# A change to a kernel

A Trainium2 kernel in Tile. Each change is traced through the code before it is run; then its result is given, and at the end why.

## The inputs

From the reference program:

~~~python
D_MODEL = 1024
BATCH = 1
SEQ = 512
DEPTH = 1
DEC_BATCH = 1
DEC_SEQ = 32
PAST_LEN = 128
CHUNK = 64
PLE_DIM = 256
M_HEADS = 4
M_INNER = 2 * D_MODEL
M_HD = M_INNER // M_HEADS
CONV_W = 4
H_EXPAND = 128
H_WIDTH = D_MODEL
H_HEADS = H_WIDTH // H_EXPAND
IN_SIZES = (M_INNER, M_INNER, M_INNER, M_HEADS, M_HEADS, H_WIDTH, H_WIDTH, H_WIDTH, H_WIDTH, D_MODEL, D_MODEL)
N_IN = 3 * M_INNER + 2 * M_HEADS + 4 * H_WIDTH + 2 * D_MODEL
EPS = 1e-6
kernel_name = 'mlstm_hgrn2_gated_stream_step'
_drawn_inputs = setup_inputs
def setup_inputs(seed: int = 0) -> dict:
    key = jax.random.key(seed)
    ks = jax.random.split(key, 32)
    nrm = lambda k, s, sc: jax.random.normal(k, s, jnp.float32) * sc
    return {
        'x_prompt': nrm(ks[0], (BATCH, SEQ, D_MODEL), 1.0),
        'x_sample': nrm(ks[1], (DEC_BATCH, DEC_SEQ, D_MODEL), 1.0),
        'state_conv': nrm(ks[2], (DEPTH, DEC_BATCH, CONV_W - 1, M_INNER), 1.0),
        'state_mlstm_C': nrm(ks[3], (DEPTH, DEC_BATCH, M_HEADS, M_HD, M_HD), 0.05),
        'state_mlstm_n': nrm(ks[4], (DEPTH, DEC_BATCH, M_HEADS, M_HD), 0.05),
        'state_mlstm_m': nrm(ks[5], (DEPTH, DEC_BATCH, M_HEADS), 1.0),
        'state_hgrn': nrm(ks[6], (DEPTH, DEC_BATCH, H_HEADS, H_EXPAND, H_EXPAND), 0.1),
        'p_prompt': nrm(ks[7], (DEPTH, BATCH, SEQ, PLE_DIM), 1.0),
        'p_sample': nrm(ks[8], (DEPTH, DEC_BATCH, DEC_SEQ, PLE_DIM), 1.0),
        'norm_g': 1.0 + nrm(ks[9], (DEPTH, D_MODEL), 0.1),
        'w_in': nrm(ks[10], (DEPTH, D_MODEL, N_IN), D_MODEL ** -0.5),
        'b_ig': nrm(ks[11], (DEPTH, M_HEADS), 0.1),
        'b_fg': jnp.linspace(3.0, 6.0, M_HEADS)[None, :] + nrm(ks[12], (DEPTH, M_HEADS), 0.1),
        'conv_w': nrm(ks[13], (DEPTH, CONV_W, M_INNER), CONV_W ** -0.5),
        'conv_b': nrm(ks[14], (DEPTH, M_INNER), 0.02),
        'w_qm': nrm(ks[15], (DEPTH, M_HEADS, M_HD, M_HD), M_HD ** -0.5),
        'w_km': nrm(ks[16], (DEPTH, M_HEADS, M_HD, M_HD), M_HD ** -0.5),
        'mnorm_g': 1.0 + nrm(ks[17], (DEPTH, M_INNER), 0.1),
        'm_skip': 1.0 + nrm(ks[18], (DEPTH, M_INNER), 0.1),
        'w_brm': nrm(ks[19], (DEPTH, M_INNER, D_MODEL), M_INNER ** -0.5),
        'hgrn_lb': nrm(ks[20], (DEPTH + 1, H_WIDTH), 0.1),
        'hnorm_g': 1.0 + nrm(ks[21], (DEPTH, H_WIDTH), 0.1),
        'w_brh': nrm(ks[22], (DEPTH, H_WIDTH, D_MODEL), H_WIDTH ** -0.5),
        'w_out': nrm(ks[23], (DEPTH, D_MODEL, D_MODEL), D_MODEL ** -0.5),
        'w_ple': nrm(ks[24], (DEPTH, PLE_DIM, D_MODEL), PLE_DIM ** -0.5),
        'w_pg': nrm(ks[25], (DEPTH, D_MODEL, D_MODEL), D_MODEL ** -0.5),
        'final_g': 1.0 + nrm(ks[26], (D_MODEL,), 0.1),
    }
def setup_inputs(seed=0):
    import zlib
    import numpy as np
    out = dict(_drawn_inputs(seed))
    spreads = {}
    factors = {'state_hgrn': 8.0, 'm_skip': 3.442}
    for name, (base, spread) in spreads.items():
        noise = np.random.default_rng([zlib.crc32(name.encode()), seed]).standard_normal(out[name].shape)
        drawn = base * np.exp(spread * noise) if base else spread * noise
        out[name] = __import__('jax').numpy.asarray(drawn.astype(out[name].dtype))
    for name, factor in factors.items():
        out[name] = (out[name] * factor).astype(out[name].dtype)
    return out
~~~

## The kernel

This version passes the check below. Parts that the changes do not touch are left out, as marked.

~~~python
from contextlib import ExitStack, nullcontext
import numpy as np
import concourse.bass as bass
import concourse.tile as tile
from concourse import mybir
from concourse._compat import with_exitstack
F32 = mybir.dt.float32
F32R = mybir.dt.float32r
I32 = mybir.dt.int32
U8 = mybir.dt.uint8
AF = mybir.ActivationFunctionType
ALU = mybir.AluOpType
AX = mybir.AxisListType
P = 128
D = 1024
KD = D // P
# ... lines 17 to 20 left out
MH = 4
HD = 512
# ... lines 23 to 25 left out
VW = HD + 4
# ... lines 27 to 31 left out
GAP = 20
# ... lines 33 to 37 left out
WP = 512
# ... lines 39 to 43 left out
GW = 64
# ... lines 45 to 49 left out
EARLY = 16
# ... lines 51 to 59 left out
def hybrid_step(ctx: ExitStack, tc: tile.TileContext, a, o):
    nc = tc.nc
    V, S, G, PE = nc.vector, nc.scalar, nc.gpsimd, nc.tensor
    cp = ctx.enter_context(tc.tile_pool(name="cp", bufs=1))
    wp = ctx.enter_context(tc.tile_pool(name="wp", bufs=NPIECE))
    xp = ctx.enter_context(tc.tile_pool(name="xp", bufs=KD // 2))
    sp = ctx.enter_context(tc.tile_pool(name="sp", bufs=NSLOT))
    tp = ctx.enter_context(tc.tile_pool(name="tp", bufs=2))
    pa = ctx.enter_context(tc.tile_pool(name="pa", bufs=2, space=bass.MemoryType.PSUM))
    dr = ctx.enter_context(tc.tile_pool(name="dr", bufs=1, space=bass.MemoryType.DRAM))
    pd = ctx.enter_context(tc.tile_pool(name="pd", bufs=4, space=bass.MemoryType.PSUM))
    def slot(name, dt=F32):
        return sp.tile([P, SLOT], dt, tag="s", name=name)
    def eslot(name, dt=F32):
        return sp.tile([P, SLOT], dt, tag="e", name=name, bufs=NEVAC)
    def small(name, shape, dt=F32, bufs=2, tag=None):
        return tp.tile(shape, dt, tag=tag or name, name=name, bufs=bufs)
    def two(ap):
        return ap.rearrange("p (a b) -> p a b", a=2)
    def phalves(name):
        return [pd.tile([P, 512], F32, tag="h", name=f"{name}{b}") for b in range(2)]
    def half(b):
        return slice(b * TH, (b + 1) * TH)
    def paux(name):
        return pa.tile([P, 2, 512], F32, tag="a", name=name)
# ... lines 85 to 97 left out
        raw = wp.tile([P, WP], F32, tag="wr", name=name, bufs=NRAW)
# ... lines 99 to 101 left out
    def split_piece(raw, name, cols=WP, chunk=WP, eng=V):
        hi = wp.tile([P, WP], F32R, tag="wh", name=name + "h")
        lo = wp.tile([P, WP], F32R, tag="wl", name=name + "l")
        for c in range(0, cols, chunk):
            c = slice(c, min(c + chunk, cols))
            high = S.copy(hi[:, c], raw[:, c])
            low = eng.tensor_tensor(lo[:, c], raw[:, c], hi[:, c].bitcast(F32), ALU.subtract)
        made[name] = high, low
        return hi, lo
    def weight(src, name, cols=1024, eng=V, chunk=WP):
        raws = [(raw_piece(src[:, c : min(c + WP, cols)], f"{name}r{c}"), min(WP, cols - c)) for c in range(0, cols, WP)]
        return [split_piece(r, f"{name}{i}", n, chunk, eng) for i, (r, n) in enumerate(raws)]
# ... lines 114 to 146 left out
        for _ in range(iters):
# ... lines 148 to 168 left out
    ident = cp.tile([P, P], F32, name="ident")
# ... lines 170 to 235 left out
    uo = cp.tile([P, 16, 2, 3], F32, name="uo")
    ya_d = dr.tile([KD, P, T], F32, name="ya_d")
    ya = []
    st8 = [dict(ub=[], cc=[], cs=[], vt=[], z=[]) for _ in range(MH)]
# ... lines 240 to 254 left out
    def xf_sums(k):
        ring = f"x{int(k in (1, 2))}"
        h = xp.tile([P, 4, TH], F32R, tag=ring, name=f"xfh{k}")
        l = xp.tile([P, 4, TH], F32R, tag=ring, name=f"xfl{k}")
        u = cp.tile([P, T], F32, tag="lm", name=f"xu{k}")
        x11, x12 = u[:, one], u[:, other]
        x21, x22 = (tp.tile([P, TH], F32, tag="half", name=f"xv{k}{b}", bufs=3) for b in range(2))
        (h1, l1), (h2, l2) = ([t.bitcast(F32) for t in xs[i]] for i in (k, k + KD // 2))
        V.tensor_tensor(u, h1, l1, ALU.add)
        for b, t in enumerate((x21, x22)):
            V.tensor_tensor(t, h2[:, half(b)], l2[:, half(b)], ALU.add)
        V.tensor_tensor(x11, x11, x12, ALU.subtract)
        V.tensor_tensor(x12, x22, x12, ALU.subtract)
        V.tensor_tensor(x22, x11, x22, ALU.add)
        V.tensor_tensor(x21, x22, x21, ALU.subtract)
        S.copy(h[:, :2], two(u))
        V.tensor_tensor(l[:, :2], two(u), h[:, :2].bitcast(F32), ALU.subtract)
        S.copy(h[:, 2], x21)
        V.tensor_tensor(l[:, 2], x21, h[:, 2].bitcast(F32), ALU.subtract)
        S.mul(h[:, 3], x22, -1.0)
        V.scalar_tensor_tensor(l[:, 3], x22, -1.0, h[:, 3].bitcast(F32), ALU.mult, ALU.subtract)
        return h, l
    xf = [None] * (KD // 2)
    w_in = a["w_in"]
    class One:
# ... lines 280 to 284 left out
        def blocks(self, times):
            return [
                (
                    times[i],
                    [(self.unit, i // 2)] if i % 2 == 0 else [],
                    self.prepare(i // 2) if i % 2 == 0 else None,
                    self.run(i),
# ... lines 292 to 295 left out
        def prepare(self, i):
            def make(raw):
                if i == 0:
                    self.w = []
                self.w.append(split_piece(raw[self.unit, i], f"wi{self.unit}{i}"))
            return make
        def run(self, i):
            def go():
                if i == 0:
                    self.ps = phalves(f"d{self.unit}")
                halves = (slice(0, self.cut), slice(self.cut, T))
                for k in (2 * i, 2 * i + 1):
                    xh, xl = (self.src or xs)[k]
                    for j, (x, xx) in enumerate(((0, xh), (0, xl), (1, xh))):
                        for b, c in enumerate(halves):
                            PE.matmul(
                                self.ps[b][:, : c.stop - c.start],
                                part(self.w, k * P, P, x),
                                xx[:, c],
                                start=(k == 0 and j == 0),
                                stop=(k == KD - 1 and j == 2),
                            )
                    if k == KD - 1:
                        self.then(self.ps)
                    yield
            return go
    def plain(t):
        return t, tuple(((t[:, b * TH : (b + 1) * TH], slice(0, TH)),) for b in range(2))
    class Two:
# ... lines 325 to 331 stand in the diff
                t = self.sum_tile(name)
                nc.sync.dma_start(t, w_in[b][:, :WP])
                G.dma_start(t, w_in[u][:, i * WP : (i + 1) * WP], accum_op=ALU.add)
        def sum_tile(self, name):
            self.sums[name] = wp.tile([P, WP], F32, tag="wu", name=f"w{name}{self.unit}", bufs=NSUM)
            return self.sums[name]
        def blocks(self, times):
            a, b = self.unit, self.other
            k = self.keys
            s1 = [] if self.early else [(b, 0), (b, 1)]
            if not self.grows:
                return [
                    (times[0], [(a, 0)], self.make("a11"), self.run("a11", 0, True, self.after1), []),
                    (times[1], s1, self.make("s2"), self.run("s2", 0, False, self.after6), []),
                    (times[2], [(a, 1)], self.make("a12"), self.run("a12", 1, True, self.after2), []),
                    (times[3], [], self.make("s3"), self.run("s3", 0, False, self.after7), []),
                    (times[4], [], self.make("s1"), self.run("s1", 1, True, self.after5), []),
                    (times[5], [], self.make("a22"), self.run("a22", 0, False, self.after4), [k[1]]),
                    (times[6], [], self.make("s4"), self.run("s4", 1, False, self.after3), [k[0]]),
                ]
            return [
                (times[0], [(a, 0)], self.make("a11"), self.run("a11", 0, True, self.after1), []),
                (times[1], [(a, 1)], self.make("a12"), self.run("a12", 1, True, self.after2), []),
                (times[2], [], None, self.run("s1", 1, True, self.after5), []),
                (times[3], s1, self.make("s1", "s2"), self.run("s2", 0, False, self.after6), []),
                (times[4], [], self.make("s3"), self.run("s3", 0, False, self.after7), []),
                (times[5], [(b, 1)] if self.early else [], self.make("a22"), self.run("a22", 0, False, self.after4), [k[1]]),
                (times[6], [], self.make("s4"), self.run("s4", 1, False, self.after3), [k[0]]),
            ]
        def make(self, *forms):
            def go(raw):
                with tc.high_priority() if self.apart or self.urgent else nullcontext():
# ... lines 364 to 367 left out
        def form(self, form, raw):
# ... lines 369 to 372 left out
            if form == ("s1" if self.grows else "s2") and not self.early:
                add(self.sum_tile("s1"), raw[b, 0], raw[b, 1])
            if form == "s2":
                q["s2"] = q["s4"] = q["s1"] if self.grows else self.sum_tile("s2")
                add(q["s2"], q["s1"], raw[a, 0])
            if form == "s3" and not self.early:
# ... lines 379 to 381 left out
            if self.early and form == "s2" and not self.alone:
                G.dma_start(q["s4"], w_in[a][:, WP : 2 * WP], accum_op=ALU.add)
            elif form == "s2" if self.grows else form in ("s2", "a12") and "s2" in self.w and "a12" in self.w:
                add(q["s4"], q["s4"], raw[a, 1])
        def moving(self, form, k):
# ... lines 387 to 391 left out
            return tuple(x[:, n] for x in xf[k])
        def run(self, form, half, start, after):
            def go():
                if form == "a11":
                    self.ps = phalves(f"d{self.unit}")
                    self.tiles = [d() for d in self.dests]
                ps = self.ps[half][:, :TH]
                wh, wl = self.w[form]
                for k in range(KD // 2):
                    xh, xl = self.moving(form, k)
                    c = slice(k * P, (k + 1) * P)
                    for j, (ww, xx) in enumerate(((wh, xh), (wh, xl), (wl, xh))):
                        end = k == KD // 2 - 1 and j == 2
                        PE.matmul(
                            ps, ww[:, c], xx, start=(start and k == 0 and j == 0), stop=end,
                            skip_group_check=not start,
                        )
                    if k == 1:
                        yield
                after(ps)
                yield
            return go
        def keep(self, name, ps):
            t = tp.tile([P, TH], F32, tag="half", name=f"{name}{self.unit}", bufs=3)
            with tc.high_priority():
                self.kept = S.copy(t, ps)
# ... lines 418 to 448 left out
    def pair(what, f, unit, dest, then, early=False):
        return Two(
            [((what, f + i), unit + i, lambda f=f + i: dest(f), lambda t, f=f + i: then(f, t)) for i in range(2)],
            early,
        )
    ALONE, HEAD, NEXT, PAIR = (0, 1, 2, 3), (0, 3, 1, 6, 5, 9, 11), (0, 3, 5, 6, 8, 9, 11), (0, 1, 5, 4, 6, 9, 10)
    class Pump:
        def __init__(self, todo):
            self.done, self.when, self.behind, self.pairs, self.limit, self.todo = 0, {}, None, None, None, todo
            order, base = [], 0
            for n, e in enumerate(todo):
                last = todo[n - 1] if n else None
                if isinstance(e, One):
                    times, length = ALONE, 4
# ... lines 463 to 469 stand in the diff
            first = self.ids = [x[1:3] for x in sorted(order, key=lambda x: x[:3])]
            self.begins = [(first.index((n, 0)) - LEAD, e) for n, e in enumerate(todo) if isinstance(e, Two) and e.early]
            if todo[-1].__class__ is Two:
                todo[-1].alone = True
            self.order = [b for *_, b in sorted(order, key=lambda x: x[:3])]
            for i, b in enumerate(self.order):
                for key in b[4]:
                    self.when[key] = 2 * (i + 1)
# ... lines 478 to 480 left out
        def prepare(self, upto):
            while self.made < min(upto, self.limit or len(self.order)):
                b = self.order[self.made]
                while self.begins and self.begins[0][0] <= self.made:
                    self.begins.pop(0)[1].begin()
                if b[1]:
                    need = self.loads.index(b[1][-1]) + 1
                    for u, i in self.loads[self.loaded : need + RAWAHEAD]:
                        self.raw[u, i] = raw_piece(w_in[u][:, i * WP : (i + 1) * WP], f"wi{u}r{i}")
                    self.loaded = max(self.loaded, min(need + RAWAHEAD, len(self.loads)))
                if b[2]:
                    after = self.pairs if isinstance(self.todo[self.ids[self.made][0]], Two) and self.pairs else self.behind
                    with tc.issue_after(after.ins) if after is not None else nullcontext():
                        b[2](self.raw)
                self.made += 1
        def steps(self):
            for i, b in enumerate(self.order):
                self.prepare(i + 1 + AHEAD)
                yield from b[3]()
        def clear(self, n):
            while True:
                i = (self.done + n) // 2
                begun = {x for x, _ in self.ids[:i]} & {x for x, _ in self.ids[i:]}
                if (self.done + n) % 2 == 0 and len(begun) < 2:
                    return n
                n += 1
        def to(self, n):
            while self.done < n:
                next(self.rest, None)
                self.done += 1
        def run(self, chain):
            for n in chain:
                self.to(self.done + n)
        def end(self):
            for _ in self.rest:
                pass
    def conv_first(ft, ub):
        G.tensor_copy(uo[:, ft, 0, :], ub[:, 547:550])
        G.tensor_copy(uo[:, ft, 1, :], ub[:, 32:35])
# ... lines 520 to 527 left out
    def conv_silu(ft, cv):
        c = slot(f"c{ft}")
        S.activation(c[:, :NS], cv[:, :NS], AF.Silu)
        S.activation(c[:, NS:T], cv[:, 35:547], AF.Silu)
# ... lines 532 to 541 left out
    def fill(h):
        def value(f, t):
            st8[h]["vt"][f] = t
        def gate(f, t):
            act = S.activation(t[:, :T], t[:, :T], AF.Silu)
            st8[h]["z"][f] = (t, act)
# ... lines 548 to 566 left out
        todo = []
# ... lines 568 to 578 left out
    def stage_gates(fg, ig):
        ct = tp.tile([P, T + NS], F32, tag="bc", name="rst")
        rst = ct[:MH, :T]
        ct = tp.tile([P, T + NS], F32, tag="bc", name="d0")
        d0 = ct[:MH, :T]
        S.activation(fg, fg, AF.Identity, bias=gv[:, 1:2])
# ... lines 585 to 588 left out
        S.activation(e, e, AF.Ln, bias=1.0)
# ... lines 590 to 616 left out
        S.activation(em, em, AF.Exp, scale=-1.0)
# ... lines 618 to 622 left out
        nm_d = dr.tile([MH, T + NS], F32, name="nm_d")
# ... lines 624 to 635 left out
    def stage_cols(rr, wl, em, r3s):
        pc = paux("cols")
        srcs = [(rr[i], b) for i in range(NB) for b in range(NB - i)] + [(wl, b) for b in range(NB)] + [(em, b) for b in range(NB)]
        for i, (r, b) in enumerate(srcs):
            PE.transpose(pc[:, 0, 4 * i : 4 * i + 4], r[:, NS + b * P : NS + (b + 1) * P], ident[:MH, :MH])
        for i, r in enumerate(r3s):
            PE.transpose(pc[: 3 * NS, 1, 4 * i : 4 * i + 4], r, ident[:MH, :MH])
        col = cp.tile([P, 18, MH], F32, name="col")
        V.tensor_copy(col.rearrange("p a b -> p (a b)"), pc[:, 0, :72])
        cols = cp.tile([3 * NS, 3, MH], F32, name="cols")
        V.tensor_copy(cols.rearrange("p a b -> p (a b)"), pc[: 3 * NS, 1, :12])
        combo = {}
        for i in range(NB):
            for b in range(NB - i):
                combo[(b, b + i)] = len(combo)
        return col, cols, combo
    def decay_rows(h):
        bc = tp.tile([P, T + NS], F32, tag="bc", name=f"bc{h}")
        nc.sync.dma_start(bc, nm_d[h : h + 1, :].to_broadcast([P, T + NS]))
        return bc
    def stage_decay(h, bc=None, after=None):
        bc = bc or decay_rows(h)
        d01 = [slot(f"dm{h}0"), slot(f"dm{h}1")]
        d2 = slot(f"dm{h}2")
        dj = [d01[0][:, 0:512], d01[1][:, 0:384], d2[:, 0:256], d2[:, 256:384]]
        ds = d2[: 3 * NS, 384 : 384 + NS]
        for j in range(NB):
            V.tensor_tensor(dj[j][:, :P], bc[:, NS + j * P : NS + (j + 1) * P], cmask, ALU.add)
        V.tensor_tensor(ds, bc[: 3 * NS, :NS], cmask3, ALU.add)
        for j in range(NB):
            for i in range(j, NB):
                d = dj[j][:, (i - j) * P : (i - j + 1) * P]
                src = d if i == j else bc[:, NS + i * P : NS + (i + 1) * P]
                with tc.issue_after(after.ins) if after is not None else nullcontext():
                    S.activation(d, src, AF.Exp, bias=col[:, combo[(j, i)], h : h + 1])
        decayed = S.activation(ds, ds, AF.Exp, bias=cols[:, 0, h : h + 1])
        wi = cp.tile([P, NS], F32, name=f"wi{h}")
        G.tensor_copy(wi, bc[:, T : T + NS])
        st8[h].update(dj=dj, ds=ds, wi=wi, decayed=decayed)
    def triple(src, name, after=None):
        t = small(name, [P, KH, 3, NS], bufs=1)
        for f in range(KH):
            with tc.issue_after(after.ins) if after is not None else nullcontext():
                last = G.tensor_copy(t[:, f], src[f][:, :NS].rearrange("p (o t) -> p o t", o=1).to_broadcast([P, 3, NS]))
        return t.rearrange("p f o t -> p f (o t)"), last
    def stage_k(h):
        cs = st8[h]["cs"]
        kf, ks = [], []
        for u in range(2):
            w = st8[h].pop(f"wk{u}", None) or weight(a["w_km"][h, u], f"wk{h}{u}", eng=V if h else G)
            for f in range(2):
                acc = dense(w, f * P, 256, P, cs, f"k{h}{u}{f}")
                t = eslot(f"kf{h}{u}{f}")
                for b in range(2):
                    read = S.mul(t[:, half(b)], acc[b], HD**-0.5)
                if u == 0:
                    first = read
                kf.append(t)
                kh, kl = slot(f"kh{h}{u}{f}", F32R), slot(f"kl{h}{u}{f}", F32R)
                n = NP - P if h else NP
                S.copy(kh[:, :n], t[:, NS : NS + n])
                V.tensor_tensor(kl[:, :n], t[:, NS : NS + n], kh[:, :n].bitcast(F32), ALU.subtract)
                ks.append((kh, kl))
        ksm, copied = triple(kf, "ksm")
        st8[h].update(kf=kf, ks=ks, ksm=ksm, copied=copied)
        return first
    def stage_q(h, u):
        t = st8[h]
        if u == 0:
            t.update(qs=[], qf=small("qf", [P, KH * NS]), qw=small("qw", [P, KH, NS]))
            if h:
                t["qx"] = small("qx", [P, KH, P], bufs=1, tag="kws")
        with tc.high_priority() if u and not h else nullcontext():
            w = t.pop("wq", None) or weight(a["w_qm"][h, u], f"wq{h}{u}")
        for f in range(2):
            acc = dense(w, f * P, 256, P, t["cs"], f"q{h}{u}{f}")
            i = u * 2 + f
            qh, ql = [eslot(f"q{n}{h}{i}", F32R) for n in "hl"] if h else pair_tile(f"q{i}", 1)
            S.copy(t["qf"][:, i * NS : (i + 1) * NS], acc[0][:, :NS])
            for b in range(2):
                with tc.high_priority():
                    read = S.copy(qh[:, half(b)], acc[b])
                    low = V.tensor_tensor(ql[:, half(b)], acc[b], qh[:, half(b)].bitcast(F32), ALU.subtract)
            if h:
                S.copy(t["qx"][:, i], acc[1][:, TH - P :])
            t["qs"].append((qh, ql))
        if u and h:
            with tc.issue_after(read.ins):
                S.activation(small("silu", [1, 2]), ident[:1, :2], AF.Silu)
        t["read"] = read
        return low
    def stage_scores(h):
# ... lines 728 to 733 left out
        for j in range(NB):
            pn = paux(f"sc{h}{j}")
# ... lines 736 to 756 left out
            with tc.high_priority():
                S.copy(sh, dj[j])
                low = V.tensor_tensor(sl, dj[j], sh.bitcast(F32), ALU.subtract)
            st.append((sh, sl))
        pn = paux(f"scs{h}")
# ... lines 762 to 773 left out
        st8[h].update(st=st, dss=dss)
        return low
    def memory(h, f, kw, vv, pool=paux, after=None):
        pn = pool(f"C{h}{f}")
        pn = pn if isinstance(pn, list) else [pn[:, 0], pn[:, 1]]
# ... lines 779 to 812 left out
    def mchain(h, pump):
        t = st8[h]
        kf, ksm, wi = t["kf"], t["ksm"], t["wi"]
        kw = []
        for b in range(NB):
            yield 4 if h else 1
            pt = paux(f"kt{h}{b}")
            for f in range(KH):
                PE.transpose(pt[:, 0, f * P : (f + 1) * P], kf[f][:, NS + b * P : NS + (b + 1) * P], ident)
            kh, kl = slot(f"kwh{h}{b}", F32R), slot(f"kwl{h}{b}", F32R)
            wc = col[:, 10 + b, h : h + 1]
# ... lines 824 to 827 left out
        yield 4 if h else 2
        pt = paux(f"kts{h}")
        for f in range(KH):
            PE.transpose(pt[: 3 * NS, 0, f * P : (f + 1) * P], ksm[:, f], ident)
        kws = small("kws", [3 * NS, HD], F32R, bufs=1)
        wc = cols[:, 1, h : h + 1]
        with tc.high_priority():
            S.mul(kws, pt[: 3 * NS, 0, :], wc)
            lo = slice(2 * NS, 3 * NS)
            low = V.scalar_tensor_tensor(kws[lo], pt[lo, 0, :], wc[lo], kws[lo].bitcast(F32), ALU.mult, ALU.subtract)
        c0 = [eslot(f"c0{h}{f}") for f in range(KH)]
        for f in range(KH):
            t["c0"] = nc.sync.dma_start(c0[f][:, :VW], a["C0"][h, f])
        if h == 0:
            vv, vs = t["vv"], t["vs"]
        else:
            yield max(0, max(pump.when["v", f] for f in range(KH)) - pump.done)
            vt = t["vt"]
            vv = []
            for b in range(NB):
                yield 1
                pt = paux(f"vt{h}{b}")
                for f in range(KH):
                    PE.transpose(pt[:, 0, f * P : (f + 1) * P], vt[f][:, NS + b * P : NS + (b + 1) * P], ident)
# ... lines 852 to 861 left out
                vv.append((vh, vl))
            yield 1
            pt = paux(f"vts{h}")
            vsm, copied = triple(vt, "vsm", t["copied"])
            for f in range(KH):
                PE.transpose(pt[: 3 * NS, 0, f * P : (f + 1) * P], vsm[:, f], ident)
            vs = small("vs", [3 * NS, VW], F32R, bufs=1)
            with tc.high_priority():
                S.copy(vs[:, :HD], pt[: 3 * NS, 0, :])
            G.tensor_copy(vs[:, HD:VW], vone)
            lo = slice(NS, 2 * NS)
            with tc.high_priority():
                low = V.tensor_tensor(vs[lo, :HD], pt[lo, 0, :], vs[lo, :HD].bitcast(F32), ALU.subtract)
        yield 3
        def new_memory(f, g):
            pn = pd.tile([P, 512], F32, tag="h", name=f"Cs{h}{f}{g}")
            v = slice(g * VH, (g + 1) * VH)
            PE.matmul(pn[:, :VH], kws[:, f * P : (f + 1) * P], vs[:, v], start=True, stop=True)
            with tc.high_priority():
                V.scalar_tensor_tensor(c0[f][:, v], c0[f][:, v], wi[:, NS - 1 : NS], pn[:, :VH], ALU.mult, ALU.add)
            if g:
                nc.sync.dma_start(o["Cs"][h, f], c0[f][:, :VW])
        parts = [(f, g) for f in range(KH) for g in range(2)]
        st, dss, qw = (t[k] for k in ("st", "dss", "qw"))
        def sample():
            pn = paux(f"nm{h}{NB}")
            for g in range(2):
                v = slice(g * VH, (g + 1) * VH)
                for f in range(KH):
                    PE.matmul(pn[f * NS : (f + 1) * NS, g, :VH], qw[:, f], c0[f][:, v], start=True, stop=f > 0)
                PE.matmul(pn[:NS, g, :VH], dss, vs[:, v], start=False, stop=True)
            ysm = eslot(f"y{h}{NB}")
            with tc.high_priority():
                first = S.copy(two(ysm[:, :VW]), pn[:, :, :VH])
                for f in range(1, KH):
                    last = V.tensor_tensor(
                        two(ysm[:NS, :VW]), pn[f * NS : (f + 1) * NS, :, :VH], two(ysm[:NS, :VW]), ALU.add
                    )
            return ysm, first, last
        if h < MH - 1:
            ysm, read, last = sample()
            if h == 0:
                with tc.issue_after(last.ins):
                    for k in (1, 2):
                        xf[k] = xf_sums(k)
            yield 1 if h else 2
        if h == MH - 1:
            for b in range(NB):
                for i in range(2):
                    nc.sync.dma_start(kv_d[b, i, :, :HD], kw[b][i][:, :HD].bitcast(F32))
                    nc.sync.dma_start(kv_d[NB + b, i, :, :VW], vv[b][i][:, :VW].bitcast(F32))
        else:
            for f in range(KH):
                for _ in memory(h, f, kw, vv, after=read):
                    pass
                new_memory(*parts.pop(0))
        stt = small("stat", [P, NB + 1, 2])
        den = small("den", [P, NB + 1])
        emc = small("emc", [P, NB + 1])
# ... lines 921 to 923 left out
        V.tensor_copy(emc[:, :NB], col[:, 14:18, h])
        V.tensor_copy(emc[:NS, NB : NB + 1], cols[:NS, 2, h : h + 1])
        def numbers(i, p, y):
            bs = small("bs", [P, 6])
# ... lines 928 to 933 left out
        for i in range(NB):
            pn = paux(f"nm{h}{i}")
            for j in range(i + 1):
                for q, (x, y) in enumerate(((0, 0), (0, 1), (1, 0))):
                    for g in range(2):
                        PE.matmul(
                            pn[:, g, :VH],
                            st[j][x][:, (i - j) * P : (i - j + 1) * P],
                            vv[j][y][:, g * VH : (g + 1) * VH],
# ... lines 943 to 948 left out
            with tc.high_priority():
                S.copy(two(y[:, :VW]), pn[:, :, :VH])
                numbers(i, P, y)
            yb.append(y)
            if i == 0 and h == MH - 1:
                ysm, *_ = sample()
                numbers(NB, NS, ysm)
            if i == 1 and h == MH - 1:
                yield 1
        yb.append(ysm)
        n5 = NB + 1
        with tc.high_priority():
# ... lines 961 to 963 left out
            vr, rs = small("vr", [P, n5]), small("rs", [P, n5])
# ... lines 965 to 969 left out
            mrs = small("mrs", [P, n5])
            V.scalar_tensor_tensor(mrs, stt[:, :, 0], -1.0, rs, ALU.mult, ALU.mult)
            for i in range(n5):
                p = P if i < NB else NS
                y = yb[i][:p, :HD]
                if i % 2:
                    S.activation(y, y, AF.Identity, scale=rs[:p, i : i + 1], bias=mrs[:p, i : i + 1])
                else:
                    V.tensor_scalar(y, y, stt[:p, i, 0:1], rs[:p, i : i + 1], ALU.subtract, ALU.mult)
        hs = []
        for f in range(KH):
# ... lines 981 to 987 stand in the diff
                PE.transpose(pt[:, 0, b * P : (b + 1) * P], yb[b][:, f * P : (f + 1) * P], ident)
            PE.transpose(pt[:, 1, :P], yb[NB][:, f * P : (f + 1) * P], ident)
            c, (z, act) = t["cc"][f], t["z"][f]
            with tc.issue_after(act.ins):
                S.mul(c[:, :T], c[:, :T], vcol(V_SK + ft))
            g = vcol(V_MG + ft)
            with tc.high_priority():
                V.scalar_tensor_tensor(c[:, NS:T], pt[:, 0, :], g, c[:, NS:T], ALU.mult, ALU.add)
# ... lines 996 to 1000 left out
    def stage_br(h, after=None):
        hs = st8[h]["hs"]
        if h == 0:
            with tc.issue_after(made["hm3"][0].ins):
                conv(1)
        adds = []
        for u in range(4):
            first = after if u == 0 else adds[2 * u - 2] if h == MH - 1 and u > 1 else None
            if h == 0 and u < 2:
                first = st8[0]["c0"]
            with tc.issue_after(first.ins) if first is not None else nullcontext():
                w = weight(a["w_brm"][h, u], f"wbm{h}{u}")
            for f in range(2):
                y = eslot(f"y{h}{u}{f}")[:, :T]
# ... lines 1015 to 1027 left out
            if h + 1 < MH and len(st8[h + 1]["cc"]) < KH:
                conv(h + 1)
        st8[h].clear()
        return made[f"wbm{h}31"][1]
    lb, lc = cp.tile([P, HH], F32, name="lb"), cp.tile([P, HH], F32, name="lc")
    def hgrn_bounds(decayed, after):
        l0, l1 = vec[:, V_LB : V_LB + HH], vec[:, V_LB + HH : V_LB + 2 * HH]
        lm, le = small("lbm", [P, HH]), small("lbe", [P, 2, HH])
        with tc.issue_after(after.ins):
            V.tensor_tensor(lm, l0, l1, ALU.max)
            V.tensor_tensor(le[:, 0, :], l0, lm, ALU.subtract)
            V.tensor_tensor(le[:, 1, :], l1, lm, ALU.subtract)
        with tc.issue_after(decayed.ins):
            S.activation(le, le, AF.Exp)
        def rest():
            V.tensor_tensor(lm, le[:, 0, :], le[:, 1, :], ALU.add)
            V.reciprocal(lm, lm)
            V.tensor_tensor(lb, le[:, 0, :], lm, ALU.mult)
            V.tensor_tensor(lc, le[:, 1, :], lm, ALU.mult)
        return rest
    def level_masks():
        lmask, smask = masks()
        sxt = small("sxt", [P, P + 2 * NS], bufs=1, tag="vsm")
        nc.sync.dma_start(sxt, a["sxt"])
        for i, c in enumerate(LEVELS):
            V.tensor_scalar(
                lmask[:, i, : 2 * P].rearrange("p (b t) -> p b t", b=2),
                sxt[:, :P].rearrange("p (o t) -> p o t", o=1).to_broadcast([P, 2, P]),
                float(c),
                None,
                ALU.is_ge,
            )
        V.tensor_scalar(smask, sxt[:, P : P + NS], 0.5, None, ALU.is_ge)
        V.tensor_scalar(lmask[:, QUADS, 2 * P :], sxt[:, P + NS :], 0.5, None, ALU.is_ge)
        return lmask, smask
    with tc.manual_schedule(engines={mybir.EngineType.Activation, mybir.EngineType.DVE, mybir.EngineType.PE}):
# ... lines 1064 to 1066 left out
        for _ in range(WARM):
# ... lines 1068 to 1131 left out
        def norm_low(k):
            return V.tensor_tensor(xs[k][1], xt[k][:, :T], xs[k][0].bitcast(F32), ALU.subtract)
        cc, cs, vv0 = [], [], []
        def silu():
# ... lines 1136 to 1196 left out
        pump = Pump(fill(0))
        for k in range(KD):
            if k == 1:
# ... lines 1200 to 1206 left out
                gates = stage_gates(fg, ig)
                next(gates)
                value_weight()
                value_weight()
                next(gates)
# ... lines 1212 to 1214 left out
            if k == 2:
                value_weight()
                norm_low(0)
                norm_low(1)
                norm(2)
                norm(3)
                norm_low(2)
                pump.prepare(1)
                norm_low(3)
                pump.prepare(3)
# ... lines 1225 to 1242 left out
        pump.prepare(5)
        value_out()
        value_out()
        pump.prepare(7)
        pump.limit = 8
        norm(4)
        norm_low(4)
        norm(5)
        st8[0]["wk0"] = weight(a["w_km"][0, 0], "wk00")
        norm_low(5)
        norm(6)
        norm(7)
        st8[0]["wk1"] = weight(a["w_km"][0, 1], "wk01")
        vs0 = small("vs", [3 * NS, VW], F32R, bufs=1)
        with tc.issue_after(summed.ins):
            G.tensor_copy(vs0[:, HD:VW], vone)
    def sample_values():
        vsum = slot("vsum")[:NS, :HD]
        S.copy(vsum, vq[:NS, 0, :])
        for j in range(1, NB):
            V.tensor_tensor(vsum, vq[j * NS : (j + 1) * NS, 0, :], vsum, ALU.add)
        for i in (0, 2):
            S.mul(vs0[i * NS : (i + 1) * NS, :HD], vsum, r[:NS, 0:1])
# ... lines 1266 to 1324 stand in the diff
    def view(t, off, dims):
        base = t[:, 0:T]
        return bass.AP(base.tensor, base.offset + off, [list(base.ap[0])] + [list(d) for d in dims])
    chunks = ((slice(P, 2 * P), 1, 0), (slice(0, P), 0, 0), (slice(HB, HB + P), 0, 1), (slice(HB + P, T), 1, 1))
    csmp = slice(NA, HB)
    hs = [dict() for _ in range(HH)]
    gbs, yas, gated = [None] * KD, [None] * KD, {}
    def units():
        def both(h):
            if "both" not in hs[h]:
                t = sp.tile([P, 2, SLOT], F32, tag="d", name=f"hkq{h}", bufs=2)
                hs[h].update(both=(t[:, 0], t[:, 1]), pair=t)
            return hs[h]["both"]
        def forget(h, raw):
            lbc, lcc = lb[:, h : h + 1], lc[:, h : h + 1]
            tf, kk = eslot(f"tf{h}"), both(h)[0]
# ... lines 1341 to 1345 left out
            hs[h].update(tf=tf, kk=kk, kq=raw)
        def query(h, qq):
            tf, kk, kq = (hs[h][k] for k in ("tf", "kk", "kq"))
            q0 = eslot(f"q0{h}")
# ... lines 1350 to 1355 left out
            hs[h].update(q0=q0, qq=qq)
        def behind(h, then, t):
            if h:
                then(h, t)
            else:
                later.append(lambda: then(h, t))
        def value_tile(h):
            t = eslot(f"hi{h}")
# ... lines 1364 to 1369 left out
        def gate(h, t):
            sg = slot(f"sg{h}")
            S.activation(sg[:, :T], t[:, :T], AF.Sigmoid)
            V.tensor_tensor(t[:, :T], t[:, :T], sg[:, :T], ALU.mult)
            hs[h]["gg"] = t
# ... lines 1375 to 1383 left out
        for h in range(HH):
            first = Two(
                [
                    (("q", h), 48 + h, lambda h=h: plain(both(h)[1]), lambda t, h=h: behind(h, query, t)),
                    (
                        ("f", h),
                        56 + h,
                        lambda h=h: plain((slot if h else eslot)(f"kq{h}")),
                        lambda t, h=h: behind(h, forget, t),
                    ),
                ],
                h > 0,
                h == 0,
# ... lines 1397 to 1409 stand in the diff
                pair("gb", f, 88 + f, lambda f: plain(eslot(f"gb{f}")), merge_b, True),
# ... lines 1411 to 1416 stand in the diff
            out=out, in_=x, compare_op=ALU.is_gt, fill=0.0, base=0, pattern=[[-sign, n]], channel_multiplier=sign
        )
    def chain(h):
        tf, kk, q0, qq, kq, ii = (hs[h][k] for k in ("tf", "kk", "q0", "qq", "kq", "ii"))
        at = tp.tile([P, NA + P], F32, tag="bc", name=f"at{h}")
        G.memset(at, 0.0)
        snap = small("snap", [P, 2, QUADS, NS], bufs=1, tag="ksm")
        dg = small("dg", [P, 5])
# ... lines 1425 to 1428 left out
        for li, c in enumerate(LEVELS):
            smp = li == QUADS
            n = HB if smp else NA
            km = tp.tile([P, NA], F32, tag="vs", name=f"km{h}{c}", bufs=1)
            pump.behind = held[-1] if held else None
            with tc.high_priority():
                low = S.copy(
# ... lines 1436 to 1440 left out
            held.append(low)
            yield STEPS[li]
            pn = paux(f"pl{h}{c}")
            for b in range(2):
                out, dims = pn[:, 0, b * P : (b + 1) * P], ((2 * c, P // (2 * c)), (HB + c, 2), (1, c))
# ... lines 1446 to 1448 left out
            if smp:
                PE.matmul(pn[:, 0, NA:HB], kk[:, NA : NA + P], qq[:, csmp], start=True, stop=True)
                ks, qs = (snap[:, i].rearrange("p l t -> p (l t)") for i in range(2))
                PE.matmul(pn[:, 1, :P], ks, qs, start=True, stop=True)
# ... lines 1453 to 1456 left out
            with tc.high_priority():
                for t, lo, m, first, _ in sides:
# ... lines 1459 to 1461 left out
                    d = bass.AP(
                        t.tensor, t.offset + 1 - first, [list(t.ap[0]), [2 * first - 1, 2], [2, m], [0, c]]
# ... lines 1464 to 1468 left out
                else:
                    for t, _, m, _, o_ in sides:
                        V.tensor_tensor(tn[:, o_ : o_ + m], t[:, ::2], t[:, 1::2], ALU.mult)
                V.copy_predicated(at[:, :n], lmask[:, li, :n], pn[:, 0, :n])
                if smp:
                    for i in range(QUADS):
                        d = slice(i * NS, (i + 1) * NS)
                        V.copy_predicated(at[d, NA:HB], smask[d], pn[d, 1, d])
# ... lines 1477 to 1480 left out
            if li == 0:
                yield 1
                pn = paux(f"pd{h}")
# ... lines 1484 to 1522 left out
        yield 2
        pu = paux(f"su{h}")
# ... lines 1525 to 1541 left out
        sn = small("sn", [P, P], tag="qf")
        V.scalar_tensor_tensor(sn, s0, tsmp, pu[:, 1, :P], ALU.mult, ALU.add)
        nc.sync.dma_start(o["Ss"][h], sn)
        yield 2
        po = paux(f"ho{h}")
# ... lines 1547 to 1556 left out
        hv, hr = small("hv", [P, 5]), small("hr", [P, 5])
        osq = small("osq", [P, P], bufs=1, tag="vsm")
        for b in range(NB):
            S.activation(osq, ov[:, b * P : (b + 1) * P], AF.Square, accum_out=hv[:, b : b + 1])
        S.activation(osq, osb, AF.Square, accum_out=hv[:, NB : NB + 1])
# ... lines 1562 to 1571 left out
        hs[h].update(ov=ov, osb=osb)
    def finish(h):
        ov, osb, gg = (hs[h][k] for k in ("ov", "osb", "gg"))
        pt = paux(f"hoT{h}")
        for b, (_, _, j) in enumerate(chunks):
            PE.transpose(pt[:, 0, b * P : (b + 1) * P], ov[:, b * P : (b + 1) * P], ident if j else anti)
        PE.transpose(pt[:, 1, :P], osb, anti)
        g = vcol(V_HG + h)
        ob = slot(f"ob{h}")
        V.scalar_tensor_tensor(ob[:, NS:T], pt[:, 0, :], g, gg[:, NS:T], ALU.mult, ALU.mult)
# ... lines 1582 to 1593 stand in the diff
        for h in range(HH):
            pump.to(pump.when["i", h])
            pump.run(chain(h))
        pump.to(pump.done + 16)
        finish(HH - 1)
        pump.end()
    ps_, ple = [], []
    for k in range(2):
        t = slot(f"p{k}")
        nc.sync.dma_start(t[:, :T], a["pT"][k])
        with tc.issue_after(gated[KD // 2 + k].ins):
            ps_.append(split(t[:, :T], f"ps{k}"))
    def ple_units(n):
        for f in range(len(ple), len(ple) + n):
            w = weight(a["w_ple"][f], f"wple{f}", cols=2 * P)
            acc = dense(w, 0, P, P, ps_, f"ple{f}")
            t = eslot(f"pleo{f}")
# ... lines 1611 to 1614 left out
    obs = [psplit(t[:, :T], f"os{h}", h // (KD // 2)) for h, t in enumerate(obf)]
    ple_units(2)
    ys = xs
    for f in range(KD):
        w = weight(a["w_brh"][f], f"wbh{f}")
# ... lines 1620 to 1629 left out
    for f in range(KD):
        t = slot(f"h1{f}")
        nc.sync.dma_start(t[:, :T], a["xT"][f, :, :T])
        w = weight(a["w_out"][f], f"wo{f}")
# ... lines 1634 to 1639 left out
    kw, vv = xs[:NB], xs[NB:]
    blocks = ((0, P), (P, P), (2 * P, TH - 2 * P))
    def pg_unit(b, f):
        c = slice(b * TH, (b + 1) * TH)
        w = weight(a["w_pg"][f], f"wp{b}{f}")
        ps = pd.tile([P, 512], F32, tag="h", name=f"pg{b}{f}")[:, :TH]
# ... lines 1646 to 1650 left out
        t = eslot(f"pg{b}{f}")
# ... lines 1652 to 1676 left out
    with tc.manual_schedule(engines={mybir.EngineType.PE}):
# ... lines 1678 to 1690 left out
        for _ in range(TAIL[0]):
            next(rest)
        r = rms_cols(squares[1], blocks, "r11")
        for _ in range(TAIL[1]):
            next(rest)
        norm_out(1, norm_bcast(1, r))
        for _ in rest:
# ... lines 1698 to 1705 left out
def _sxt():
# ... lines 1707 to 1709 left out
    last = (p < NS) & (p > u) & ((p ^ u) >= NS // 2)
    return np.concatenate([p ^ t, band, last], axis=1).astype(np.float32)
def kernel(**inputs):
# ... lines 1713 to 1717 left out
    gate = np.zeros((D, GW), np.float32)
# ... lines 1719 to 1764 left out
    ins = {k: nc.dram_tensor("in_" + k, v.shape, mybir.dt.from_np(v.dtype), kind="ExternalInput").ap() for k, v in arrays.items()}
# ... lines 1766 to 1783 left out
~~~

## The check

Each version is built for the chip and then run in the instruction-level simulator with its race detector on. The run must end, and the outputs must be finite and agree with the reference within bounds. A version can fail by a data race, a semaphore race, a deadlock, NaN or inf, wrong values, a read of memory that it has not written, or a refusal by the build. The simulator fills memory that was never written with NaN and refuses most reads of bytes that still belong to an earlier tile. Tile gives a tile its slot at its first write; tiles of one tag take their slots in the order in which the code first writes them, while other ready work may be reordered; a deadlock over slots is found when the kernel is built. The race detector takes semaphore waits and drains, with what follows from them, as order. Queue order serves between TensorE's matmuls and transposes, except in the row-tile case below; on another engine it does not order a compute instruction's write after an earlier compute instruction's read, whatever the distance. It also counts as data races, when nothing orders them, two engines on one PSUM bank and 32-partition quadrant, reads included; two matmuls from different row tiles of one tiling mode into one bank and quadrant; and two Pool instructions in which different Q7 cores both read or both write the same 16 partitions, the cores being counted from each operand's start partition. A wait on an engine's compute instruction covers its earlier compute instructions. Most reads of SBUF or PSUM bytes last written under another tensor's name are refused, padding included.

## Change 1, to the kernel above

~~~diff
--- before.py
+++ after.py
@@ -325,7 +325,7 @@
         def __init__(self, outs, early=False, apart=False):
             self.keys, (self.unit, self.other), self.dests, self.thens = zip(*outs)
             self.sums, self.w, self.t, self.late, self.early, self.apart = {}, {}, {}, None, early, apart
-            self.grows, self.alone, self.urgent, self.kept = early or apart, False, False, None
+            self.grows, self.alone, self.urgent, self.gap, self.kept = early or apart, False, False, False, None
         def begin(self):
             a, b = self.unit, self.other
             for name, u, i in (("s1", b, 1), ("s3", a, 0)):
@@ -463,7 +463,7 @@
                 elif not e.grows:
                     times, length = NEXT if isinstance(last, Two) else HEAD, 7
                 else:
-                    times, length = PAIR, 11 if e.apart else 7
+                    times, length = PAIR, 11 if e.gap else 7
                 for i, b in enumerate(e.blocks(times)):
                     order.append((base + b[0], n, i, b))
                 base += length
@@ -981,7 +981,7 @@
             while parts:
                 yield 4
                 new_memory(*parts.pop(0))
-            yield max(GAP - (16 if h == MH - 1 else 0 if h else 4) if f == 0 else 1 if h else 2, pump.when["z", f] - pump.done)
+            yield max(GAP - (6 if h == MH - 1 else 0 if h else 4) if f == 0 else 1 if h else 2, pump.when["z", f] - pump.done)
             ft = h * KH + f
             pt = paux(f"yt{ft}")
             for b in range(NB):
@@ -1266,59 +1266,7 @@
         V.scalar_tensor_tensor(
             vs0[NS : 2 * NS, :HD], vsum, r[:NS, 0:1], vs0[:NS, :HD].bitcast(F32), ALU.mult, ALU.subtract
         )
-    with tc.manual_schedule(engines={mybir.EngineType.PE}):
-        for h in range(MH):
-            if h:
-                stage_decay(h)
-            else:
-                st8[0].update(vv=vv0, vs=vs0, cc=cc, cs=cs)
-                pump.to(EARLY)
-                st8[0]["last"] = st8[0]["copies"][1]
-                with tc.issue_after(st8[0]["last"].ins):
-                    next(gates)
-                    norm_low(6)
-                    norm_low(7)
-            kread = stage_k(h)
-            if h == 0:
-                st8[0]["wq"] = weight(a["w_qm"][0, 0], "wq00")
-                with tc.issue_after(kread.ins):
-                    *_, (nm_d, *rows) = gates
-            stage_q(h, 0)
-            if h == 0:
-                with tc.issue_after(st8[0]["read"].ins):
-                    sample_values()
-                with tc.issue_after(st8[0]["last"].ins):
-                    for k in (0, 3):
-                        xf[k] = xf_sums(k)
-                col, cols, combo = stage_cols(*rows)
-                bc0 = decay_rows(h)
-                pump.limit = 9
-                pump.prepare(9)
-            low = stage_q(h, 1)
-            if h == 0:
-                stage_decay(h, bc0, st8[0]["read"])
-                lower_bounds = hgrn_bounds(st8[0]["decayed"], low)
-                with tc.issue_after(st8[0]["decayed"].ins):
-                    S.activation(small("silu", [1, 2]), ident[:1, :2], AF.Silu)
-                pump.limit = None
-                pump.behind = low
-                pump.to(EARLY + 2)
-            else:
-                pump = Pump(fill(h))
-                pump.to(2)
-            low = stage_scores(h)
-            if h == 0:
-                pump.pairs = low
-                with tc.issue_after(low.ins):
-                    lower_bounds()
-            pump.run(mchain(h, pump))
-            pump.end()
-            if h < MH - 1:
-                last = stage_br(h)
-            if h == 0:
-                with tc.issue_after(last.ins):
-                    lmask, smask = level_masks()
-    nc.scalar.dma_start(o["u"], uo)
+    obf, held, later = [], [], []
     NA = NP // 2
     def unrev(t):
         return t[:, HB - 1 :: -1]
@@ -1397,13 +1345,15 @@
             )
             first.alone = h == 1
             yield first
-            yield Two(
+            second = Two(
                 [
-                    (("g", h), 72 + h, lambda h=h: plain(eslot(f"hg{h}")), lambda t, h=h: gate(h, t)),
+                    (("g", h), 72 + h, lambda h=h: plain(eslot(f"hg{h}")), lambda t, h=h: behind(h, gate, t)),
                     (("i", h), 64 + h, lambda h=h: value_tile(h), lambda t, h=h: value(h, t)),
                 ],
                 True,
             )
+            second.gap = h == 0
+            yield second
         for f in range(0, KD, 2):
             for e in (
                 pair("ga", f, 80 + f, lambda f: plain(eslot(f"ga{f}")), merge_a, True),
@@ -1411,6 +1361,61 @@
             ):
                 e.alone = True
                 yield e
+    with tc.manual_schedule(engines={mybir.EngineType.PE}):
+        for h in range(MH):
+            if h:
+                stage_decay(h)
+            else:
+                st8[0].update(vv=vv0, vs=vs0, cc=cc, cs=cs)
+                pump.to(EARLY)
+                st8[0]["last"] = st8[0]["copies"][1]
+                with tc.issue_after(st8[0]["last"].ins):
+                    next(gates)
+                    norm_low(6)
+                    norm_low(7)
+            kread = stage_k(h)
+            if h == 0:
+                st8[0]["wq"] = weight(a["w_qm"][0, 0], "wq00")
+                with tc.issue_after(kread.ins):
+                    *_, (nm_d, *rows) = gates
+            stage_q(h, 0)
+            if h == 0:
+                with tc.issue_after(st8[0]["read"].ins):
+                    sample_values()
+                with tc.issue_after(st8[0]["last"].ins):
+                    for k in (0, 3):
+                        xf[k] = xf_sums(k)
+                col, cols, combo = stage_cols(*rows)
+                bc0 = decay_rows(h)
+                pump.limit = 9
+                pump.prepare(9)
+            low = stage_q(h, 1)
+            if h == 0:
+                stage_decay(h, bc0, st8[0]["read"])
+                lower_bounds = hgrn_bounds(st8[0]["decayed"], low)
+                with tc.issue_after(st8[0]["decayed"].ins):
+                    S.activation(small("silu", [1, 2]), ident[:1, :2], AF.Silu)
+                pump.limit = None
+                pump.behind = low
+                pump.to(EARLY + 2)
+            else:
+                pump = Pump(fill(h) + (list(units()) if h == MH - 1 else []))
+                if h == MH - 1:
+                    pump.limit = pump.when["g", 0] // 2
+                pump.to(2)
+            low = stage_scores(h)
+            if h == 0:
+                pump.pairs = low
+                with tc.issue_after(low.ins):
+                    lower_bounds()
+            pump.run(mchain(h, pump))
+            if h < MH - 1:
+                pump.end()
+                last = stage_br(h)
+            if h == 0:
+                with tc.issue_after(last.ins):
+                    lmask, smask = level_masks()
+    nc.scalar.dma_start(o["u"], uo)
     def triangle(out, x, sign):
         n = x.shape[-1]
         G.affine_select(
@@ -1582,12 +1587,9 @@
         V.scalar_tensor_tensor(ob[:, :NS], pt[:, 1, P - NS : P], g, gg[:, :NS], ALU.mult, ALU.mult)
         obf.append(ob)
         hs[h].clear()
-    obf, held, later = [], [], []
     with tc.manual_schedule(engines={mybir.EngineType.PE}):
-        pump = Pump(list(units()))
-        pump.limit = pump.when["q", 0] // 2
-        pump.to(pump.when["q", 0])
-        stage_br(MH - 1, pump.todo[0].kept)
+        pump.to(pump.when["g", 0])
+        stage_br(MH - 1, pump.todo[5].kept)
         for then in later:
             then()
         pump.limit = None
~~~

### Trace

1. Hunks in order.
 - `Two.__init__` gains `self.gap = False`.
 - `Pump.__init__` spaces a grown pair by 11 when `e.gap`, no longer when `e.apart`.
 - `mchain`, h = 3, first wait: `GAP - 16` = 4 becomes `GAP - 6` = 14.
 - The head loop moves below `units()`; `obf, held, later` are made before it.
 - `units()` names the second pair `second`, defers `gate` of head 0 through `behind`, and sets `second.gap = h == 0`.
 - For h = 3 the pump holds `fill(3)` plus every unit, with limit `when["g", 0] // 2`, and `pump.end()` is dropped.
 - `stage_br(MH - 1, ...)` follows `when["g", 0]` and takes `todo[5].kept`. The touched tags are PSUM `h` (4 bufs) and SBUF `e`, `s`, `d`, `half`.

2. Are all names bound before `list(units())` runs? `hs`, `gbs`, `yas`, `gated`, `chunks`, `csmp`, `NA` and `view` now stand above the loop. `hs` inside `mchain` and `stage_br` is local, so the outer list is not overwritten. `lb` and `lc` are tiles made earlier, written by `lower_bounds()` at h = 0. `triangle` stands below the loop, and no printed line of `units()` calls it. This closes as far as printed.

3. Is `gate` for head 0 still run? `behind` appends it to `later`, and `for then in later: then()` follows `stage_br`. The lambda closes over the inner `h` argument. `chain(0)` reads q, f and i data after that loop, and `finish(0)` reads `gg`. The values are unchanged.

4. Which units does the limit cover? `fill(3)` builds its list in omitted lines; `todo[5]` fits four pairs (v, v, z, z), then q/f as 4 and g/i as 5. With six pairs of seven blocks, `("g", 0)` is `k[0]`, on the last block of pair 5. The gap of 11 places pair 6 at base 46, after pair 5's last time 45. Thus `when["g", 0]` = 84, limit = 42, and at that point no pair is half done. `stage_br` can take its two `h` tiles there. That boundary closes.

5. Can the longer overlap exhaust tag `h`? A pair calls `phalves`; half 0 gets its slot at a11, half 1 at its first form. In `PAIR` the second half starts at time 1 (a12). Half 0 is released by a22's reader, half 1 by s4's reader. `NEXT` = (0, 3, 5, 6, 8, 9, 11) starts half 1 at 5, while the previous pair ends at its 11, which is 4 on the new base. So two `NEXT` pairs hold at most three slots and leave one for `Cs`.

6. Take `fill(3)` as non-grown pairs, the default of `pair`. Pair 3 has base 21: a22 at 30, s4 at 32. Pair 4 (`apart`, hence grown) has base 28: a11 at 28, a12 at 29. The sorted list before time 28 is 0, 1, 3, 5, 6, 7 and 9 to 27, which is 25 blocks. Block 25 is pair 4 a11, block 26 pair 3 s1, block 27 pair 4 a12, block 28 pair 3 a22. From the first step of block 27 (`done` = 55) until a22's second step (`done` = 58) four `h` slots are held. The gap setting does not separate pairs 3 and 4, nor 4 and 5: pair 4 has `gap` False and length 7.

7. Where does `mchain(3)` place `new_memory`? Start: `pump.to(2)`. Four `yield 4` give 18, the next 4 gives 22. The wait for v ends at `when["v", ...]`: pair 1's s4 at time 18 is block 15, so 32. Four `yield 1` give 36, then 37, then `yield 3` gives 40, and `i == 1` gives 41. Then `while parts: yield 4; new_memory(...)` gives 45, 49, 53, 57. Before the change `fill(3)` was exhausted at 56, so 57 met no open pair. Now 57 is the middle of pair 3's a22, with four slots held.

8. What happens at 57? `new_memory` creates `pd.tile([P, 512], F32, tag="h")` and its first write is a matmul. PE is under `manual_schedule`, so that matmul precedes the second step of a22. It needs a slot; the earliest release is half 0 of pair 3, whose last matmuls come after it on PE. Pair 3's half 1 waits for s4, later still, and pair 4 later again. Neither the evacuating copy nor any other engine can break this.

9. Does the position depend on omitted lines? If `fill(3)` were grown instead, the blocks 5 and 6 of each following group place a12 at steps 54 to 56 and a22 at 56 to 58, so 57 falls there as well. A second meeting exists: pair 5's a12 is block 34, pair 4's a22 block 35, so 69 to 71 hold four slots, and the eighth-part sequence 61, 65, 69 touches it.

10. Does the chain stay inside 84? If all eight parts are waited for, `done` reaches 73, then 87 with the new 14, past the 42 prepared blocks; `self.w[form]` of pair 6 would then be missing while the kernel is being built. If four parts are popped in omitted lines, the total is 71 to 74 and stays inside. The printed lines cannot settle which.

11. Do deferred tiles add pressure on `e`? `hg0` and the value tile now live beside the `y` tiles of `stage_br`. `NEVAC` is not printed, so no sum can be formed. It is a further slot risk. Data races look unlikely, since Tile orders all the new overlap through tile tracking, and `kv_d` accesses are unchanged.

12. Weighing: the arithmetic and deferred consumers are sound. The fault met first on the printed counts is a fifth `h` tile requested at `done` = 57 while pairs 3 and 4 hold four slots, a slot cycle found at build. Unprinted yields could shift it, so the forecast is a deadlock held with moderate confidence, with the step overrun of step 10 behind it.

Verdict before the run: it deadlocks (chance of passing: 41 in 100).

### Result

The version deadlocked.

~~~text
DeadlockException: Deadlock detected!
Tile at2_9881 (needed by I-9882, InstMemset from kernel.py::1427) is waiting for a slot of tag 'bc' of pool 'tp' (bufs=2); all of that tag's slots are held by at0_8899, at1_9407.
Tile Cs331_8278 (needed by I-8279, InstMatmult from kernel.py::879) is waiting for a slot of tag 'h' of pool 'pd' (bufs=4); all of that tag's slots are held by d460_7866, d461_7867, d480_8199, d481_8200.
Tile wa1172h_8312 (needed by I-8314, InstTensorCopy from kernel.py::107) is waiting for a slot of tag 'wh' of pool 'wp' (bufs=5); all of that tag's slots are held by wa2246h_8195, ws148h_8249, ws248h_8254, ws348h_8292, ws446h_8217.
Tile wbm30r0_8586 (needed by I-8587, InstDMACopy from kernel.py::99) is waiting for a slot of tag 'wr' of pool 'wp' (bufs=8); all of that tag's slots are held by wi49r0_8245, wi49r1_8310, wi56r1_7994, wi64r1_8243, wi72r0_8131, wi72r1_8171, wi73r0_8330, wi73r1_8508.
Tile ws173_8918 (needed by I-8919, InstDMACopy from kernel.py::333) is waiting for a slot of tag 'wu' of pool 'wp' (bufs=5); all of that tag's slots are held by ws148_8247, ws149_8453, ws172_8237, ws349_8456, ws372_8240.
If the tiles on a line above must be live at the same time, raise bufs= for their tag or give some of them another tag.
  line 1769, in kernel: with tile.TileContext(nc) as tc:
~~~

## Trying a fix

Steps 7 and 8 found it: `Cs331_8278`, the eighth part, is the request at 57, and `d460`, `d461`, `d480`, `d481` are the four holders of `h`. Four earlier parts are likely popped in left-out lines, so the last wait must end by 54.

~~~diff
--- before.py
+++ after.py
@@ -980,5 +980,5 @@
         for f in range(KH):
             while parts:
-                yield 4
+                yield 3 if h == MH - 1 else 4
                 new_memory(*parts.pop(0))
             yield max(GAP - (6 if h == MH - 1 else 0 if h else 4) if f == 0 else 1 if h else 2, pump.when["z", f] - pump.done)
~~~

The waits for head 3 become 44, 47, 50 and 53. At 53 pair 3 holds two `h` slots and pair 4 one, so `Cs331` takes the fourth, and its Vector reader frees it without later PE work. The gap of 14 then ends at 67, after the last `z` at 60 and inside 84. The other reported tags look like followers of this block. The main risk is a slot cycle on `e` or `s`, whose counts are not printed. Chance of passing: 72 in 100.

The patched version passed the check.

The run confirms that the shifted waits clear the build and that no second fault follows; it was not run on a chip. "must end by 54" is too strict: a wait ending at 58, after a22's second step, also finds a free slot. The patch cures the fault but gives up four pump steps around the last parts. The four earlier pops are a guess at left-out lines; no other place needs mending.

## Why change 1 failed

The rule comes from the manual PE order and the slot rule of a tag: when every slot of the tag is live, a matmul that needs a new slot must not stand ahead of later PE matmuls without which none of those slots is freed. Before the change these lines were protected because the pump of head 3 held `fill(3)` alone and was exhausted after 28 blocks, at 56, so the last part met no open pair.

On a chip. The build stops while the instructions are being ordered, so no program exists and nothing reaches a chip.

The trace in hindsight. The forecast of a deadlock was right, and steps 6 to 8 decided it. Steps 4 and 7 rested on left-out lines for `todo[5]` and the count. The last of eight parts fits 57 if four were popped earlier in left-out lines, which takes step 10 to its harmless branch: 71 to 74, short of 84. Step 9's second meeting at 69 to 71 is then not reached by `new_memory`. On the same count, the patched version asks for its last part at 53. Step 1's list of touched tags is too short: the joined pairs also write weight tiles of `wr`, `wh` and `wu`, which the message lists. Step 11's doubt about `e` got no support, since the message lists no such tag and the patched version passed.

To carry over. When separate pumps are joined so that their pairs overlap, sort the merged blocks, count the live tiles of each shared tag at each step, and place every other user of that tag in the manual PE order against that count.
